# A change to a kernel

A Trainium2 kernel in raw Bass. Each change is traced through the code before it is run; then its result is given, and at the end why.

## The inputs

From the reference program:

~~~python
D_MODEL = 1024
BATCH = 1
SEQ = 128
DEPTH = 1
DEC_BATCH = 1
DEC_SEQ = 512
PAST_LEN = 128
GRID_W = 64
HEAD_DIM = 64
N_Q_HEADS = 8
N_KV_HEADS = 2
GQA_GROUP = N_Q_HEADS // N_KV_HEADS
D_ATTN = N_Q_HEADS * HEAD_DIM
D_KV = N_KV_HEADS * HEAD_DIM
RWKV_HEAD = 64
N_RWKV_HEADS = 8
D_RWKV = N_RWKV_HEADS * RWKV_HEAD
DECAY_LORA = 32
AAA_LORA = 32
GATE_LORA = 96
D_RWKV_IN = 3 * D_RWKV + 2 * DECAY_LORA + 2 * AAA_LORA + GATE_LORA
D_IN = D_ATTN + 2 * D_KV + D_RWKV_IN
D_MIX = D_ATTN + D_RWKV
RWKV_SPLITS = [D_RWKV, 2 * D_RWKV, 3 * D_RWKV, 3 * D_RWKV + 2 * DECAY_LORA, 3 * D_RWKV + 2 * DECAY_LORA + 2 * AAA_LORA]
N_GROUPS = 4
EXPERTS_PER_GROUP = 4
N_EXPERTS = N_GROUPS * EXPERTS_PER_GROUP
TOP_K_FINE = 2
D_EXPERT = 512
Q_BLOCK = 128
ROPE_THETA = 10000.0
NORM_EPS = 1e-6
GN_EPS = 64e-5
DECAY_SCALE = 0.6065306597
kernel_name = 'hymba_gqa_rwkv7_hmoe_diffusion_step'
~~~

The reference program's inputs, by name, type and shape:

~~~text
x_prompt: float32 [1, 128, 1024]
x_sample: float32 [1, 512, 1024]
cache_k: float32 [1, 1, 128, 2, 64]
cache_v: float32 [1, 1, 128, 2, 64]
state_rwkv: float32 [1, 1, 2, 8, 64, 64]
c: float32 [1, 1024]
c_ctx: float32 [1024]
w_mod: float32 [1, 1024, 6144]
b_mod: float32 [1, 6144]
norm1_g: float32 [1, 1024]
norm2_g: float32 [1, 1024]
w_in: float32 [1, 1024, 2528]
mu_shift: float32 [1, 2, 1760]
q_norm_g: float32 [1, 64]
k_norm_g: float32 [1, 64]
w0: float32 [1, 2, 512]
w_lora_up: float32 [1, 2, 32, 512]
a0: float32 [1, 2, 512]
a_lora_up: float32 [1, 2, 32, 512]
g_lora_up: float32 [1, 96, 512]
k_k: float32 [1, 512]
k_a: float32 [1, 512]
r_k: float32 [1, 8, 64]
ln_x_g: float32 [1, 512]
ln_x_b: float32 [1, 512]
w_out: float32 [1, 1024, 1024]
router_c: float32 [1, 1024, 4]
router_c_b: float32 [1, 4]
router_f: float32 [1, 1024, 16]
router_f_b: float32 [1, 16]
exp_gate: float32 [1, 16, 1024, 512]
exp_up: float32 [1, 16, 1024, 512]
exp_down: float32 [1, 16, 512, 1024]
~~~

## The kernel

This version passes the check below. Parts that the changes do not touch are left out, as marked.

~~~python
from contextlib import ExitStack
import numpy as np
import concourse.bass as bass
from concourse import mybir
F32 = mybir.dt.float32
I32 = mybir.dt.int32
ACT = mybir.ActivationFunctionType
ALU = mybir.AluOpType
AX = mybir.AxisListType
P = 128
D = 1024
KT = D // P
T_CTX, T_LAT = 128, 512
T = T_CTX + T_LAT
NTT = T // P
# ... lines 16 to 19 left out
D_QKV = D_ATTN + 2 * D_KV
PAST = 128
D_RWKV = 512
NC4 = D_RWKV // P
LORA_IN = 128
GATE_LORA = 96
NET = 14
C = 64
NCH = T // C
DS = 0.6065306597
LEVELS = 6
NG, EPG, NE = 4, 4, 16
# ... lines 32 to 34 left out
GN_EPS = 64e-5
GRID_W = 64
BIG = 3.0e38
_CONST = {}
# ... lines 39 to 45 stand in the diff
        at += n
    return at
NCONST = _const_cols()
def const_table():
    out = np.zeros((P, NCONST), np.float32)
    def put(name, value):
        a, n = _CONST[name]
        out[:, a:a + n] = np.asarray(value, np.float32).reshape(P, n)
    q = np.arange(P)
    half, pos = q // C, q % C
    put("ident", np.eye(P))
    put("istack", pos[:, None] == np.arange(C)[None])
    put("ones", np.ones((P, P)))
# ... lines 59 to 69 stand in the diff
    tt = np.arange(C)[None]
    put("mstrict", np.stack([tt > s, tt < s], 1))
    put("mincl", np.stack([tt >= s, tt <= s], 1))
    put("mnegincl", -np.stack([tt >= s, tt <= s], 1).astype(np.float32))
    hh = HD // 2
    inv = (10000.0 ** (-np.arange(0, hh, 2, dtype=np.float32) / hh)).astype(np.float32)
    tok = np.arange(T_LAT)
    rc = np.zeros((T_LAT, HD), np.float32)
    rs = np.zeros((T_LAT, HD), np.float32)
# ... lines 79 to 92 left out
class Chain:
    def __init__(self, eng, sem):
        self.eng, self.sem, self.n = eng, sem, 0
    def __call__(self, ins):
        self.n += 1
        ins.then_inc(self.sem, 1)
        self.eng.wait_ge(self.sem, self.n)
def build(nc, x_prompt, x_sample, cache_k, cache_v, state_rwkv, c, c_ctx, w_mod, b_mod, norm1_g, norm2_g, w_in,
# ... lines 101 to 104 left out
    with ctx:
        phase_sems = []
        def sem(name):
            one = nc.alloc_semaphore(name)
            phase_sems.append(one)
            return one
        top = [0]
        arena = ctx.enter_context(nc.sbuf_tensor("arena", [P, 53000], F32))
        ps = ctx.enter_context(nc.psum_tensor("ps", [P, 8, 512], F32))
        def view(at, *shape):
            n = int(np.prod(shape))
            assert at + n <= 53000, (at, n)
            v = arena[:, at:at + n]
            if len(shape) == 1:
                return v
            names = "abcdef"[:len(shape)]
            return v.rearrange("p (%s) -> p %s" % (" ".join(names), " ".join(names)), **dict(zip(names, shape)))
        def take(*shape):
            v = view(top[0], *shape)
            top[0] += int(np.prod(shape))
            return v
        const = take(NCONST)
        def cst(name, *shape):
            a, n = _CONST[name]
            v = const[:, a:a + n]
            if len(shape) < 2:
                return v
            names = "abcdef"[:len(shape)]
# ... lines 133 to 139 stand in the diff
        mu = take(2, NET)
        mu_c0 = take(NET)
        w0v, a0v = take(2, NC4), take(2, NC4)
        kkv, kav, ka1v, rkv, lngv, lnbv = (take(NC4) for _ in range(6))
# ... lines 144 to 155 left out
        CB = top[0]
        rws = view(CB, NET, T)
        qkv = view(CB + NET * T, NTT, D_QKV)
        R = CB + NET * T + NTT * D_QKV
# ... lines 160 to 163 left out
        at = R
# ... lines 165 to 177 left out
        ld_const, ld_x, ld_small, ld_ring0, ld_ring1, ld_ring2 = (
            sem(n) for n in ("ld_const", "ld_x", "ld_small", "ld_ring0", "ld_ring1", "ld_ring2"))
        ld_ring = [ld_ring0, ld_ring1, ld_ring2]
        ring_used, lora_zero, cond_ready, cond_sig = sem("ring_used"), sem("lora_zero"), sem("cond_ready"), sem("cond_sig")
        mu_ready = sem("mu_ready")
        modrow_mm, modrow_ok, bc_mm, bc_ok = sem("modrow_mm"), sem("modrow_ok"), sem("bc_mm"), sem("bc_ok")
        ld_bg = sem("ld_bg")
        ssq_ok, var_ok, std_ok, h_ok, hT_mm, hT_ok = (sem(n) for n in ("ssq_ok", "var_ok", "std_ok", "h_ok", "hT_mm", "hT_ok"))
        qkv_mm, q_ok, kv_ok, rw_mm, raw_ok, shift_ok = (sem(n) for n in ("qkv_mm", "q_ok", "kv_ok", "rw_mm", "raw_ok", "shift_ok"))
        st_cv, raw_zero = sem("st_cv"), sem("raw_zero")
        dve1, act1, pool1 = sem("dve1"), sem("act1"), sem("pool1")
# ... lines 189 to 210 left out
        with nc.Block() as block:
# ... lines 212 to 230 left out
            def _(act):
# ... lines 232 to 252 left out
                for j in range(4):
                    for cc in range(2):
                        act.wait_ge(bc_mm, n + 1)
                        dst = (shift1 if j < 2 else gain1)[:, cc, 512 * (j % 2):512 * (j % 2 + 1)]
# ... lines 257 to 280 left out
            def _(dve):
# ... lines 282 to 284 left out
                for z in range(2):
                    for m, lo, hi in ((P, 0, NET - 1), (GATE_LORA, NET - 1, NET)):
                        ins = dve.tensor_tensor(mu_c0[0:m, lo:hi], mu_c0[0:m, lo:hi], mu[0:m, z, lo:hi], ALU.subtract)
# ... lines 288 to 318 left out
                for e in range(NET):
                    m = P if e < NET - 1 else GATE_LORA
                    dve.wait_ge(raw_ok, e + 1)
                    r_, o = raw[0:m, e % 2, :], rws[0:m, e, :]
                    for k, off in ((0, 0), (1, 2)):
                        for (a, b), base in (((0, T_CTX), 0), ((T_CTX, T), T_CTX + 1)):
                            ins = dve.scalar_tensor_tensor(o[:, a:b], r_[:, base + off:base + off + b - a],
# ... lines 326 to 389 left out
        at = R
# ... lines 391 to 409 left out
        with nc.Block() as block:
# ... lines 411 to 425 left out
            def _(dve):
# ... lines 427 to 432 left out
                for tt in range(NTT):
# ... lines 434 to 452 left out
                    for k in range(4):
                        ins = dve.tensor_tensor(o4[:, :, k, :], x4[:, :, k ^ 1, :],
# ... lines 455 to 476 left out
            def _(act):
# ... lines 478 to 488 left out
                for n, (tt, h) in enumerate(units + [(0, 0)]):
# ... lines 490 to 497 left out
                    if n >= 1:
# ... lines 499 to 503 left out
                        act.activation(probT[:, m % 2, 0:wm],
                                       ps[:, 4:6, :].rearrange("p b n -> p (b n)")[:, 0:wm], ACT.Copy).then_inc(pt_ok, 1)
                for tt in range(NTT):
                    act.wait_ge(aT_mm, tt + 1)
                    act.activation(attnT[:, :, tt * P:(tt + 1) * P], ps[:, tt % 2, :].rearrange("p (j t) -> p j t", t=P),
                                   ACT.Copy).then_inc(aT_ok, 1)
# ... lines 510 to 573 left out
        chm = view(R, 2, 4, NC4, T)
        bonus = view(R + 8 * NC4 * T, NC4, T)
        at = R + 9 * NC4 * T
        t_cs, t_csm, t_e, t_em, t_ei, t_kd, t_b, t_x, t_rk = (view(at + i * T, T) for i in range(9)); at += 9 * T
# ... lines 578 to 583 stand in the diff
             "lact_ok", "wl_mm", "sig_ok", "kk_ok", "ksq_ok", "n_mm", "n_ok", "nstd_ok", "rk_ok", "bo_mm", "bo_ok",
             "cs_ok", "csm_ok", "exps_ok", "ops_done", "st_bo", "dve3", "act3"))
        def two_banks(b, m=P):
# ... lines 587 to 589 left out
        with nc.Block() as block:
# ... lines 591 to 596 left out
            def _(pe):
                pe.wait_ge(lact_ok, 1)
                n = 0
                for c4 in range(NC4):
                    for j in range(4):
                        if n >= 2:
                            pe.wait_ge(sig_ok, n - 1)
                        for hf in range(2):
                            mm = pe.matmul(ps[:, 2 * (n % 2) + hf, 0:T // 2], lorabd[:, j, c4 * P:(c4 + 1) * P],
# ... lines 606 to 611 stand in the diff
                        pe.wait_ge(n_ok, c4)
                    for hf in range(2):
                        mm = pe.matmul(ps[:, 4 + hf, 0:T // 2], blockones, ksq[:, c4, hf * T // 2:(hf + 1) * T // 2], start=True, stop=True)
                    mm.then_inc(n_mm, 1)
                    pe.wait_ge(rk_ok, c4 + 1)
# ... lines 617 to 622 left out
            def _(act):
# ... lines 624 to 627 left out
                for c4 in range(NC4):
                    for j in range(4):
                        act.wait_ge(wl_mm, n + 1)
                        dst = chm[:, j % 2, B_ if j < 2 else K_, c4, :]
# ... lines 632 to 637 stand in the diff
                for c4 in range(NC4):
                    for z in (1, 0):
                        act.wait_ge(csm_ok, n + 1)
                        act.activation(t_e, t_cs, ACT.Exp, scale=-DS)
                        act.activation(t_em, t_csm, ACT.Exp, scale=-DS)
                        act.activation(t_ei, t_cs, ACT.Exp, scale=DS)
                        last = C - 1 if z == 0 else 0
                        act.activation(pc_all[:, z, c4, :], t_cs.rearrange("p (c t) -> p c t", t=C)[:, :, last],
                                       ACT.Exp, scale=-DS).then_inc(exps_ok, 1)
                        n += 1
            @block.vector
            def _(dve):
                ch = Chain(dve, dve3)
                for c4 in range(NC4):
# ... lines 652 to 656 left out
                    dve.scalar_tensor_tensor(t_rk, rws[:, c4, :], rkv[:, c4:c4 + 1], rws[:, 4 + c4, :], ALU.mult, ALU.mult).then_inc(rk_ok, 1)
# ... lines 658 to 660 left out
                    dve.tensor_tensor(halves(bonus[:, c4, :]), two_banks(6), halves(rws[:, 8 + c4, :]), ALU.mult).then_inc(bo_ok, 1)
# ... lines 662 to 664 left out
                dve.wait_ge(sig_ok, 4 * NC4)
                n = 0
                for c4 in range(NC4):
                    kk, r_, k_ = chm[:, 0, A_, c4, :], rws[:, c4, :], rws[:, 4 + c4, :]
                    for z in (1, 0):
# ... lines 670 to 685 left out
                        dve.tensor_tensor(chm[:, z, B_, c4, :], t_b, t_ei, ALU.mult)
                        dve.tensor_tensor(chm[:, z, K_, c4, :], t_kd, t_ei, ALU.mult)
                        dve.tensor_tensor(chm[:, z, R_, c4, :], r_, t_e, ALU.mult)
                        ch(dve.tensor_tensor(chm[:, z, A_, c4, :], kk, t_em, ALU.mult))
                        n += 1
        with nc.Block() as block:
# ... lines 692 to 737 stand in the diff
            f = t0 // C
            return eng.snap((i + f) * size), eng.snap((i * -1 + (f + n - 1)) * size)
# ... lines 740 to 746 stand in the diff
                sp.wait_ge(so_ok, 1)
                for z in range(2):
                    for p in range(2):
                        sp.dma_start(new_state[0, 0, z].rearrange("(j p) v k -> p v j k", p=2)[p], rows(stage_out[:, z], p)).then_inc(st_state, 16)
# ... lines 751 to 940 stand in the diff
                        dve.wait_ge(si_mm, 1)
                        dve.tensor_copy(S, ps[:, 6:8, 0:NC4 * C].rearrange("p z (j n) -> p z j n", j=NC4)).then_inc(si_ok, 1)
                    with dve.Fori(0, n) as i:
# ... lines 944 to 983 stand in the diff
        catT = view(CB, 2 * NC4, T)
        h2T = catT
# ... lines 986 to 1011 stand in the diff
        mxc, m2c, gsum, m1f, m2f, e2 = (small_view(NTT) for _ in range(6))
        eqc, ghot, expc, lsel, eq1, hot1, l2, hot2 = (small_view(NTT, 4) for _ in range(8))
        prod = small_view(NTT, NE)
# ... lines 1015 to 1019 left out
        (ld_ring20, ld_ring21, ld_ring22, ld_in5, ld_rows5, used2, mr_mm, mr_ok, mb_mm, mb_ok, gm_ok, gsq_ok, gv_ok,
         gs_ok, yn_ok, yT_mm, g_mm, cat_ok, mix_mm, x2_ok, ss_ok, v2_ok, sd2_ok, h2_ok, h2T_mm, h2T_ok, lg_mm, lgs_ok,
         ec_ok, ex_ok, d2_ok, e2_ok, m_ok, rank_mm, slot_ok, scattered, dve5, act5) = (sem(n) for n in (
# ... lines 1023 to 1028 left out
        with nc.Block() as block:
            @block.sync
            def _(sp):
                for n, src in enumerate(chunk2):
                    if n >= 3:
                        sp.wait_ge(used2, n - 2)
                    sp.dma_start(ring2[:, n % 3], src.rearrange("(k p) n -> p k n", p=P)).then_inc(ld_ring2[n % 3], 16)
# ... lines 1036 to 1046 left out
            def _(act):
# ... lines 1048 to 1058 left out
                act.activation(yn, yacc, ACT.Square).then_inc(gsq_ok, 1)
# ... lines 1060 to 1062 left out
                for j in range(8):
                    for cc in range(2):
                        act.wait_ge(mb_mm, n + 1)
                        act.activation(mods2[j // 2][:, cc, 512 * (j % 2):512 * (j % 2 + 1)], ps[:, 6 + n % 2, :], ACT.Copy).then_inc(mb_ok, 1)
                        n += 1
                ch = Chain(act, act5)
                for tt in range(NTT):
                    act.wait_ge(x2_ok, tt + 1)
                    ins = act.activation(ps[:, 4:6, :], xs2[:, tt, :].rearrange("p (b n) -> p b n", b=2), ACT.Square, accum_out=ssq[:, tt:tt + 1])
                    ins.then_inc(ss_ok, 1)
# ... lines 1073 to 1075 left out
                for tt in range(NTT):
                    act.wait_ge(h2T_mm, tt + 1)
                    b = 2 * (tt % 2)
                    act.activation(h2T[:, :, tt * P:(tt + 1) * P],
                                   ps[:, b:b + 2, :].rearrange("p b (k t) -> p (b k) t", t=P), ACT.Copy).then_inc(h2T_ok, 1)
# ... lines 1081 to 1159 left out
            def _(dve):
# ... lines 1161 to 1163 left out
                ya = yacc.rearrange("p a b c -> p (a b) c")
# ... lines 1165 to 1232 left out
                for g in range(NG):
                    ins = dve.tensor_tensor(p4[:, :, g, :], logits[:, :, NG + 4 * g:NG + 4 * g + 4],
# ... lines 1235 to 1246 left out
                for E_, hot in ((E1, hot1), (E2, hot2)):
                    for g in range(NG):
                        ins = dve.tensor_tensor(E_[:, :, 4 * g:4 * g + 4], hot, ghot[:, :, g:g + 1].to_broadcast([P, NTT, 4]), ALU.mult)
# ... lines 1250 to 1269 left out
        at = CB
# ... lines 1271 to 1412 left out
        with nc.Block() as block:
# ... lines 1414 to 1431 left out
            def _(sp):
                for tt in range(NTT):
                    sp.wait_ge(y7, tt + 1)
                    dst = y_prompt[0] if tt == 0 else y_sample[0, (tt - 1) * P:tt * P, :]
# ... lines 1436 to 1460 left out
~~~

## The check

Each version is built for the chip and then run in the instruction-level simulator with its race detector on. The run must end, and the outputs must be finite and agree with the reference within bounds. A version can fail by a data race, a semaphore race, a deadlock, NaN or inf, wrong values, a read of memory that it has not written, or a refusal by the build. The simulator fills memory that was never written with NaN and refuses most reads of bytes that still belong to an earlier tile. The race detector takes semaphore waits and drains, with what follows from them, as order. Queue order serves between TensorE's matmuls and transposes, except in the row-tile case below; on another engine it does not order a compute instruction's write after an earlier compute instruction's read, whatever the distance. It also counts as data races, when nothing orders them, two engines on one PSUM bank and 32-partition quadrant, reads included; two matmuls from different row tiles of one tiling mode into one bank and quadrant; and two Pool instructions in which different Q7 cores both read or both write the same 16 partitions, the cores being counted from each operand's start partition. A wait on an engine's compute instruction covers its earlier compute instructions. Most reads of SBUF or PSUM bytes last written under another tensor's name are refused, padding included.

## Change 1, to the kernel above

~~~diff
--- before.py
+++ after.py
@@ -39,7 +39,7 @@
 def _const_cols():
     at = 0
     for name, n in (("ident", P), ("istack", C), ("ones", P), ("blockones", P), ("stricttri", P),
-                    ("levels", 2 * LEVELS * P), ("mstrict", 2 * C), ("mincl", 2 * C), ("mnegincl", 2 * C),
+                    ("levels", 2 * LEVELS * C), ("mstrict", 2 * C), ("mincl", 2 * C), ("mnegincl", 2 * C),
                     ("rope_c", 4 * HD), ("rope_s", 4 * HD), ("scanmask", T), ("sel", 2 * P),
                     ("prio", 4), ("tile_iota", NT)):
         _CONST[name] = (at, n)
@@ -59,11 +59,11 @@
     same = half[:, None] == half[None]
     put("blockones", same)
     put("stricttri", q[:, None] < q[None])
-    s, t = pos[:, None], pos[None]
-    lev = np.zeros((P, 2, LEVELS, P))
+    s, t = pos[:, None], np.arange(C)[None]
+    lev = np.zeros((P, 2, LEVELS, C))
     for j in range(LEVELS):
         m = 2 ** j
-        near = same & (s // (2 * m) == t // (2 * m)) & (s // m != t // m)
+        near = (s // (2 * m) == t // (2 * m)) & (s // m != t // m)
         lev[:, 0, j] = -1.0 * (near & (t > s))
         lev[:, 1, j] = -1.0 * (near & (t < s))
     put("levels", lev)
@@ -133,7 +133,7 @@
             return v.rearrange("p (%s) -> p %s" % (" ".join(names), " ".join(names)), **dict(zip(names, shape)))
         ident, istack, ones, blockones = cst("ident"), cst("istack"), cst("ones"), cst("blockones")
         stricttri = cst("stricttri")
-        levels = cst("levels", 2, LEVELS, P)
+        levels = cst("levels", 2, LEVELS, C)
         mstrict, mincl, mnegincl = cst("mstrict", 2, C), cst("mincl", 2, C), cst("mnegincl", 2, C)
         rope_c, rope_s = cst("rope_c", 4, HD), cst("rope_s", 4, HD)
         scanmask, sel = cst("scanmask"), cst("sel", 2, P)
@@ -578,6 +578,8 @@
         ksq = view(at, NC4, T)
         assert at + NC4 * T <= 53000, at
         A_, R_, B_, K_ = range(4)
+        vt = view(CB + NET * T, NCH, NC4, C)
+        vt_mm, vt_ok = sem("vt_mm"), sem("vt_ok")
         lora_in, gate_in = rws[:, 12, :], rws[:, 13, :]
         (lact_ok, wl_mm, sig_ok, kk_ok, ksq_ok, n_mm, n_ok, nstd_ok, rk_ok, bo_mm, bo_ok, cs_ok, csm_ok, exps_ok,
          ops_done, st_bo, dve3, act3) = (sem(n) for n in (
@@ -606,6 +608,17 @@
                                            lora_in[:, hf * T // 2:(hf + 1) * T // 2], start=True, stop=True)
                         mm.then_inc(wl_mm, 1)
                         n += 1
+                for ch_i in range(NCH):
+                    b = 2 * (ch_i % 2)
+                    if ch_i >= 2:
+                        pe.wait_ge(vt_ok, ch_i - 1)
+                    else:
+                        pe.wait_ge(sig_ok, 4 * NC4)
+                    for j in range(NC4):
+                        for p in range(2):
+                            r_ = slice(64 * p, 64 * p + 64)
+                            mm = pe.matmul(ps[r_, b, j * C:(j + 1) * C], rws[r_, 8 + j, ch_i * C:(ch_i + 1) * C], istack[r_, :], start=True, stop=True)
+                    mm.then_inc(vt_mm, 1)
                 for c4 in range(NC4):
                     pe.wait_ge(ksq_ok, c4 + 1)
                     if c4 >= 1:
@@ -632,6 +645,9 @@
                         bias = (w0v if j < 2 else a0v)[:, j % 2, c4:c4 + 1]
                         act.activation(halves(dst), two_banks(2 * (n % 2)), ACT.Sigmoid, bias=bias).then_inc(sig_ok, 1)
                         n += 1
+                for ch_i in range(NCH):
+                    act.wait_ge(vt_mm, ch_i + 1)
+                    act.activation(vt[:, ch_i], ps[:, 2 * (ch_i % 2), 0:NC4 * C].rearrange("p (j n) -> p j n", j=NC4), ACT.Copy).then_inc(vt_ok, 1)
                 act.wait_ge(n_ok, NC4)
                 act.activation(ksq, ksq, ACT.Sqrt).then_inc(nstd_ok, 1)
                 n = 0
@@ -692,46 +708,51 @@
             @block.gpsimd
             def _(pool):
                 nc.clear_and_free_semaphores(phase_sems)
-        BDC = NC4 * P
-        bdin = view(CB, 2, 5, NC4, P)
-        at = CB + NET * T
-        yacc = view(at, NCH, NC4, C); at += NCH * NC4 * C
+        at = CB
+        bdin = view(at, 2, 2, NC4, P); at += 4 * NC4 * P
+        ari = view(at, 2, NC4, 3, C); at += 6 * NC4 * C
+        ars = view(at, 2, 2, NC4, C); at += 4 * NC4 * C
+        assert at <= CB + 8 * T
+        at = CB + NET * T + NCH * NC4 * C
         S = view(at, 2, NC4, C); at += 2 * NC4 * C
         Vc = view(at, 2, NC4, C); at += 2 * NC4 * C
         assert at <= R
         at = R + 8 * NC4 * T
-        LTb = view(at, 2, NC4, P); at += 2 * BDC
-        Lm = view(at, 2, 2, NC4, P)
-        stage_in = view(at, 2, NC4, C)
-        stage_out = view(at + 512, 2, NC4, C)
-        at += 4 * BDC
-        bdout0 = at
-        MTb, RKb, RBb, Ktb, Btb = (view(at + i * 2 * BDC, 2, NC4, P) for i in range(5)); at += 10 * BDC
-        Zb, XTb = view(at, 2, NC4, P), view(at + 2 * BDC, 2, NC4, P); at += 4 * BDC
-        bdout1 = at
-        Xc, XTc, Zc = (view(at + i * 2 * NC4 * C, 2, NC4, C) for i in range(3)); at += 6 * NC4 * C
-        RHc, Uc = Zc, XTc
+        HC = 2 * NC4 * C
+        LTc = view(at, 2, NC4, C); at += HC
+        Lm = view(at, 2, 2, NC4, C); at += 2 * HC
+        MTc, RKc, RBc, Ktc, Btc, Xc, XTc, Zc, Uc, stage_in, stage_out = (view(at + i * HC, 2, NC4, C) for i in range(11))
+        at += 11 * HC
+        yacc = view(at, NCH, NC4, C); at += NCH * NC4 * C
+        RHc = Zc
         assert at <= 53000, at
         N_CTX = T_CTX // C
         spans = ((0, N_CTX, 0), (T_CTX, T_LAT // C, N_CTX))
+        LV = LEVELS - 1
         def sems(*names):
             return [[sem(f"{n}_{d}") for d in ("fwd", "bwd")] for n in names]
-        (bdg, bds, lm_ok, gB, gK, gT, w_mm, xt_mm, xq_mm, rhs_mm, u_mm, y_mm, sn_mm, lt_ok, rb_ok, rk_ok, tr_ok, z_ok,
-         xt_ok, xc_ok, rh_ok, uc_ok, y_ok, s_add, s_ok) = sems(
-            "bd_bkv", "bd_ar", "lm_ok", "gram_b", "gram_k", "gram_t", "w_mm", "xt_mm", "xq_mm", "rhs_mm", "u_mm",
-            "y_mm", "sn_mm", "lt_ok", "rb_ok", "rk_ok", "tr_ok", "z_ok", "xt_ok", "xc_ok", "rh_ok", "uc_ok", "y_ok",
-            "s_add", "s_ok")
+        (bdg, bds, lm_ok, xt1_ok, gB, gK, lg_mm4, w_mm, xt_mm, xq_mm, rhs_mm, u_mm, y_mm, sn_mm, lt_ok, rb_ok, rk_ok,
+         vc_ok, x1_tmp, x1_ok, z_ok, xt_ok, xc_ok, rh_ok, uc_ok, y_ok, s_add, s_ok) = sems(
+            "bd_bk", "ar_seq", "lm_ok", "xt1_ok", "gram_b", "gram_k", "gram_l", "w_mm", "xt_mm", "xq_mm", "rhs_mm", "u_mm",
+            "y_mm", "sn_mm", "lt_ok", "rb_ok", "rk_ok", "vc_ok", "x1_tmp", "x1_ok", "z_ok", "xt_ok", "xc_ok", "rh_ok",
+            "uc_ok", "y_ok", "s_add", "s_ok")
         zero4, half_ok, ld_state, st_state, so_mm, si_mm, so_ok, si_ok = (sem(n) for n in (
             "zero4", "half_ok", "ld_state", "st_state", "state_out_mm", "state_in_mm", "state_out_ok", "state_in_ok"))
-        GB, GK, GT, GV = 0, 1, 2, 3
+        settled = sem("settled")
+        GB, GK = 0, 2
+        W4, X4 = 4, 6
         def start_counts(eng, *pairs):
             for pair in pairs:
                 for one in pair:
                     eng.nop().then_inc(one, 1)
-        def quarter(bank, first=0):
-            return ps[:, bank, first:first + NC4 * C].rearrange("p (j n) -> p j n", j=NC4)
-        def diag(v, p):
-            return v[64 * p:64 * p + 64, :, 64 * p:64 * p + 64]
+        def settle(eng):
+            eng.nop().then_inc(settled, 1)
+        def quarter(bank):
+            return ps[:, bank, 0:NC4 * C].rearrange("p (j n) -> p j n", j=NC4)
+        def gram(bank, k):
+            return ps[:, bank:bank + 2, 0:6 * C].rearrange("p b (j n) -> p b j n", j=2)[:, :, :, k * C:(k + 1) * C]
+        def by2(v):
+            return v.rearrange("p (b j) n -> p b j n", b=2)
         def rows(v, p):
             return v[64 * p:64 * p + 64]
         def chunks(eng, i, t0, n, size=C):
@@ -740,7 +761,6 @@
         with nc.Block() as block:
             @block.sync
             def _(sp):
-                sp.wait_ge(so_mm, 1)
                 for z in range(2):
                     for p in range(2):
                         sp.dma_start(rows(stage_in[:, z], p), state_rwkv[0, 0, z].rearrange("(j p) v k -> p v j k", p=2)[p]).then_inc(ld_state, 16)
@@ -751,190 +771,156 @@
                 sp.wait_ge(st_state, 64)
             @block.gpsimd
             def _(pool):
-                pool.memset(view(CB, 10 * BDC), 0.0).then_inc(zero4, 1)
-                pool.memset(LTb, 0.0).then_inc(zero4, 1)
-                pool.memset(view(bdout0, bdout1 - bdout0), 0.0).then_inc(zero4, 1)
+                pool.memset(bdin, 0.0).then_inc(zero4, 1)
+                pool.tensor_copy(ari[:, :, :, 2, :].rearrange("p z j n -> p (z j) n"), istack.unsqueeze(1).to_broadcast([P, 2 * NC4, C])).then_inc(zero4, 1)
                 pool.memset(S, 0.0).then_inc(zero4, 1)
                 pool.memset(yacc, 0.0).then_inc(zero4, 1)
-                pool.wait_ge(zero4, 5)
-                start_counts(pool, bdg, bds, lm_ok)
+                pool.wait_ge(zero4, 4)
+                start_counts(pool, bdg, bds, lm_ok, xt1_ok)
                 for t0, n, s0 in spans:
-                    if t0:
-                        pool.wait_ge(st_state, 64)
-                        pool.wait_ge(si_mm, 1)
                     with pool.Fori(0, n) as i:
                         s = i + s0
                         tok = chunks(pool, i, t0, n)
                         for z in range(2):
-                            pool.wait_ge(gT[z], s + 1)
+                            pool.wait_ge(gK[z], s + 1)
+                            pool.wait_ge(lg_mm4[z], s + 1)
                             for p in range(2):
+                                settle(pool)
                                 r_ = slice(64 * p, 64 * p + 64)
-                                pool.tensor_copy(bdin[r_, z, 2:4, :, 64 * p:64 * p + 64].rearrange("p a j t -> p (a j) t"),
-                                                 chm[r_, z, 2:4, :, bass.ds(tok[z], C)].rearrange("p a j t -> p (a j) t"))
-                                ins = pool.tensor_copy(diag(bdin[:, z, 4], p), rws[r_, 8:12, bass.ds(tok[z], C)])
-                                if p == 0:
-                                    ins.then_inc(half_ok, 1)
-                                    pool.wait_ge(half_ok, s * 4 + z + 1)
+                                ins = pool.tensor_copy(bdin[r_, z, :, :, 64 * p:64 * p + 64].rearrange("p a j t -> p (a j) t"),
+                                                       chm[r_, z, 2:4, :, bass.ds(tok[z], C)].rearrange("p a j t -> p (a j) t"))
+                                ins.then_inc(half_ok, 1)
+                                pool.wait_ge(half_ok, s * 4 + 2 * z + p + 1)
+                            settle(pool)
+                            for a in range(2):
+                                ins = pool.tensor_copy(ari[:, z, :, a, :], chm[:, z, a, :, bass.ds(tok[z], C)])
                             ins.then_inc(bdg[z], 1)
-                            pool.wait_ge(bdg[z], s + 2)
-                        def level(z, j):
+                        def level(z, l):
                             pool.wait_ge(lt_ok[z], s + 2)
-                            pool.wait_ge(w_mm[z], s * LEVELS + max(j - 1, 0) + 1)
-                            pool.tensor_tensor(Lm[:, z, j % 2], LTb[:, z], levels[:, z, j].unsqueeze(1).to_broadcast([P, NC4, P]),
+                            pool.wait_ge(w_mm[z], s * LV + max(l - 2, 0) + 1)
+                            pool.tensor_tensor(Lm[:, z, l % 2], LTc[:, z], levels[:, z, l].unsqueeze(1).to_broadcast([P, NC4, C]),
                                                ALU.mult).then_inc(lm_ok[z], 1)
-                        for j in range(2):
+                        for z in range(2):
+                            pool.wait_ge(lt_ok[z], s + 2)
+                            pool.tensor_tensor(XTc[:, z], LTc[:, z], levels[:, z, 0].unsqueeze(1).to_broadcast([P, NC4, C]), ALU.mult).then_inc(xt1_ok[z], 1)
+                            level(z, 1)
+                            pool.wait_ge(xt1_ok[z], s * 2 + 2)
+                            pool.tensor_tensor(XTc[:, z], XTc[:, z], istack.unsqueeze(1).to_broadcast([P, NC4, C]), ALU.add).then_inc(xt1_ok[z], 1)
+                        for l in range(2, LEVELS):
                             for z in range(2):
-                                level(z, j)
-                        pool.wait_ge(lm_ok[1], s * LEVELS + 2 + 1)
-                        for z in range(2):
-                            pool.wait_ge(y_mm[z], s + 1)
-                            for p in range(2):
-                                r_ = slice(64 * p, 64 * p + 64)
-                                ins = pool.tensor_copy(bdin[r_, z, 0:2, :, 64 * p:64 * p + 64].rearrange("p a j t -> p (a j) t"),
-                                                       chm[r_, z, 0:2, :, bass.ds(tok[z], C)].rearrange("p a j t -> p (a j) t"))
-                                if p == 0:
-                                    ins.then_inc(half_ok, 1)
-                                    pool.wait_ge(half_ok, s * 4 + z + 3)
-                            ins.then_inc(bds[z], 1)
-                            pool.wait_ge(bds[z], s + 2)
-                        for j in range(2, LEVELS):
-                            for z in range(2):
-                                level(z, j)
+                                level(z, l)
+                                if l == 2:
+                                    pool.wait_ge(y_mm[z], s + 1)
+                                    settle(pool)
+                                    pool.tensor_copy(ars[:, z].rearrange("p a j t -> p (a j) t"),
+                                                     chm[:, z, 0:2, :, bass.ds(tok[z], C)].rearrange("p a j t -> p (a j) t")).then_inc(bds[z], 1)
             @block.tensor
             def _(pe):
-                pe.wait_ge(zero4, 5)
-                start_counts(pe, gB, gK, gT, w_mm, xt_mm, xq_mm, rhs_mm, u_mm, y_mm, sn_mm)
+                pe.wait_ge(zero4, 4)
+                start_counts(pe, gB, gK, lg_mm4, w_mm, xt_mm, xq_mm, rhs_mm, u_mm, y_mm, sn_mm)
+                def product(bank, z, terms):
+                    settle(pe)
+                    for j in range(NC4):
+                        for k, (lhs, rhs) in enumerate(terms):
+                            for p in range(2):
+                                r_ = rhs if rhs is istack else rhs[:, j]
+                                mm = pe.matmul(ps[64 * p:64 * p + 64, bank + z, j * C:(j + 1) * C], rows(lhs[:, j], p), rows(r_, p),
+                                               start=(k == 0), stop=(k == len(terms) - 1))
+                    return mm
                 for t0, n, s0 in spans:
                     if t0:
                         for z in range(2):
                             pe.wait_ge(s_ok[z], s0 + 1)
-                            for p in range(2):
-                                for j in range(NC4):
-                                    mm = pe.matmul(ps[64 * p:64 * p + 64, 4 + z, j * C:(j + 1) * C], rows(S[:, z, j], p), rows(istack, p), start=True, stop=True)
+                            mm = product(W4, z, [(S[:, z], istack)])
                         mm.then_inc(so_mm, 1)
                         pe.wait_ge(ld_state, 64)
                         pe.wait_ge(y_ok[0], s0 + 1)
                         pe.wait_ge(y_ok[1], s0 + 1)
                         for z in range(2):
-                            for p in range(2):
-                                for j in range(NC4):
-                                    mm = pe.matmul(ps[64 * p:64 * p + 64, 6 + z, j * C:(j + 1) * C], rows(stage_in[:, z, j], p), rows(istack, p), start=True, stop=True)
+                            mm = product(X4, z, [(stage_in[:, z], istack)])
                         mm.then_inc(si_mm, 1)
                         pe.wait_ge(so_ok, 1)
                         pe.wait_ge(si_ok, 1)
                     with pe.Fori(0, n) as i:
                         s = i + s0
-                        tok = chunks(pe, i, t0, n)
                         for z in range(2):
                             prev = s if z == 0 else s + 1
                             pe.wait_ge(bdg[z], s + 2)
-                            ar = [chm[:, z, 0:2, j, bass.ds(tok[z], C)] for j in range(NC4)]
                             pe.wait_ge(rb_ok[1 - z], prev + 1)
+                            for bank, a, free, done in ((GB, 0, rb_ok, gB), (GK, 1, rk_ok, gK)):
+                                pe.wait_ge(free[1 - z], prev + 1)
+                                for j in range(NC4):
+                                    mm = pe.matmul(ps[:, bank + j // 2, (j % 2) * 3 * C:(j % 2 + 1) * 3 * C], bdin[:, z, a, j],
+                                                   ari[:, z, j].rearrange("p a n -> p (a n)"), start=True, stop=True)
+                                mm.then_inc(done[z], 1)
+                            pe.wait_ge(s_ok[z], s + 1)
+                            settle(pe)
                             for j in range(NC4):
-                                mm = pe.matmul(ps[:, GB, j * P:(j + 1) * P], bdin[:, z, B_, j], ar[j], start=True, stop=True)
-                            mm.then_inc(gB[z], 1)
-                            pe.wait_ge(rk_ok[1 - z], prev + 1)
-                            for j in range(NC4):
-                                mm = pe.matmul(ps[:, GK, j * P:(j + 1) * P], bdin[:, z, K_, j], ar[j], start=True, stop=True)
-                            mm.then_inc(gK[z], 1)
-                            pe.wait_ge(tr_ok[1 - z], prev + 1)
-                            for j in range(NC4):
-                                pe.matmul(ps[:, GT, j * C:(j + 1) * C], bdin[:, z, K_, j], istack, start=True, stop=True)
-                            for j in range(NC4):
-                                pe.matmul(ps[:, GT, 256 + j * C:256 + (j + 1) * C], bdin[:, z, B_, j], istack, start=True, stop=True)
-                            for j in range(NC4):
-                                mm = pe.matmul(ps[:, GV, j * C:(j + 1) * C], bdin[:, z, 4, j], istack, start=True, stop=True)
-                            mm.then_inc(gT[z], 1)
-                        for l in range(LEVELS):
+                                for p in range(2):
+                                    mm = pe.matmul(ps[64 * p:64 * p + 64, W4 + z, j * C:(j + 1) * C], rows(ari[:, z, j, 0], p),
+                                                   rows(bdin[:, z, 0, j], p)[:, 64 * p:64 * p + 64], start=True, stop=True)
+                            mm.then_inc(lg_mm4[z], 1)
+                        for l in range(1, LEVELS):
                             for z in range(2):
-                                pe.wait_ge(lm_ok[z], s * LEVELS + l + 2)
-                                if l == 0:
-                                    pe.wait_ge(s_ok[z], s + 1)
+                                pe.wait_ge(lm_ok[z], s * LV + l + 1)
+                                if l == 1:
+                                    pe.wait_ge(x1_ok[z], s + 2)
                                 else:
-                                    pe.wait_ge(xt_ok[z], s * LEVELS + l + 1)
-                                if l >= 2:
-                                    pe.wait_ge(xc_ok[z], s * 4 + (l - 1) + 1)
-                                for j in range(NC4):
-                                    mm = pe.matmul(ps[:, 4 + z, j * C:(j + 1) * C], Lm[:, z, l % 2, j],
-                                                   istack if l == 0 else Xc[:, z, j], start=True, stop=True)
-                                mm.then_inc(w_mm[z], 1)
+                                    pe.wait_ge(xt_ok[z], s * LV + l)
+                                    pe.wait_ge(xc_ok[z], s * (LV - 1) + l)
+                                product(W4, z, [(Lm[:, z, l % 2], Xc[:, z])]).then_inc(w_mm[z], 1)
                             for z in range(2):
-                                pe.wait_ge(z_ok[z], s * LEVELS + l + 2)
-                                if 1 <= l < LEVELS - 1:
-                                    if l == 1:
-                                        pe.wait_ge(y_ok[z], s + 1)
-                                    for j in range(NC4):
-                                        mm = pe.matmul(ps[:, 6 + z, j * C:(j + 1) * C], XTb[:, z, j], Zc[:, z, j], start=True, stop=True)
-                                    mm.then_inc(xq_mm[z], 1)
-                                for j in range(NC4):
-                                    mm = pe.matmul(ps[:, 4 + z, j * C:(j + 1) * C], Zb[:, z, j],
-                                                   istack if l == 0 else XTc[:, z, j], start=True, stop=True)
-                                mm.then_inc(xt_mm[z], 1)
+                                pe.wait_ge(z_ok[z], s * LV + l + 1)
+                                if l == 1:
+                                    pe.wait_ge(xt1_ok[z], s * 2 + 3)
+                                    pe.wait_ge(y_ok[z], s + 1)
+                                if l < LEVELS - 1:
+                                    product(X4, z, [(XTc[:, z], Zc[:, z])]).then_inc(xq_mm[z], 1)
+                                product(W4, z, [(Zc[:, z], XTc[:, z])]).then_inc(xt_mm[z], 1)
                         for z in range(2):
                             pe.wait_ge(bds[z], s + 2)
                             pe.wait_ge(rk_ok[z], s + 2)
-                            pe.wait_ge(tr_ok[z], s + 2)
-                            pe.wait_ge(xc_ok[z], s * 4 + 4 + 1)
-                            for j in range(NC4):
-                                pe.matmul(ps[:, 6 + z, j * C:(j + 1) * C], bdin[:, z, A_, j], S[:, z, j], start=True, stop=False)
-                                mm = pe.matmul(ps[:, 6 + z, j * C:(j + 1) * C], MTb[:, z, j], Vc[:, z, j], start=False, stop=True)
-                            mm.then_inc(rhs_mm[z], 1)
+                            pe.wait_ge(vc_ok[z], s + 2)
+                            pe.wait_ge(xc_ok[z], s * (LV - 1) + LV)
+                            product(X4, z, [(ars[:, z, 0], S[:, z]), (MTc[:, z], Vc[:, z])]).then_inc(rhs_mm[z], 1)
                         for z in range(2):
                             pe.wait_ge(rh_ok[z], s + 2)
-                            pe.wait_ge(xt_ok[z], s * LEVELS + LEVELS + 1)
-                            for j in range(NC4):
-                                mm = pe.matmul(ps[:, 4 + z, j * C:(j + 1) * C], XTb[:, z, j], RHc[:, z, j], start=True, stop=True)
-                            mm.then_inc(u_mm[z], 1)
+                            pe.wait_ge(xt_ok[z], s * LV + LV + 1)
+                            product(W4, z, [(XTc[:, z], RHc[:, z])]).then_inc(u_mm[z], 1)
                         for z in range(2):
                             pe.wait_ge(uc_ok[z], s + 2)
-                            pe.wait_ge(rb_ok[z], s + 2)
-                            for j in range(NC4):
-                                out = ps[:, 6 + z, j * C:(j + 1) * C]
-                                pe.matmul(out, bdin[:, z, R_, j], S[:, z, j], start=True, stop=False)
-                                pe.matmul(out, RKb[:, z, j], Vc[:, z, j], start=False, stop=False)
-                                mm = pe.matmul(out, RBb[:, z, j], Uc[:, z, j], start=False, stop=True)
-                            mm.then_inc(y_mm[z], 1)
-                            for j in range(NC4):
-                                out = ps[:, 4 + z, j * C:(j + 1) * C]
-                                pe.matmul(out, Ktb[:, z, j], Vc[:, z, j], start=True, stop=False)
-                                mm = pe.matmul(out, Btb[:, z, j], Uc[:, z, j], start=False, stop=True)
-                            mm.then_inc(sn_mm[z], 1)
+                            product(X4, z, [(ars[:, z, 1], S[:, z]), (RKc[:, z], Vc[:, z]), (RBc[:, z], Uc[:, z])]).then_inc(y_mm[z], 1)
+                            product(W4, z, [(Ktc[:, z], Vc[:, z]), (Btc[:, z], Uc[:, z])]).then_inc(sn_mm[z], 1)
             @block.scalar
             def _(act):
-                act.wait_ge(zero4, 5)
-                start_counts(act, tr_ok, xt_ok, uc_ok)
+                act.wait_ge(zero4, 4)
+                start_counts(act, vc_ok, xt_ok, uc_ok)
                 for t0, n, s0 in spans:
                     if t0:
                         act.wait_ge(so_mm, 1)
                         act.activation(stage_out, ps[:, 4:6, 0:NC4 * C].rearrange("p z (j n) -> p z j n", j=NC4), ACT.Copy).then_inc(so_ok, 1)
                     with act.Fori(0, n) as i:
                         s = i + s0
+                        chunk = chunks(act, i, t0, n, 1)
                         for z in range(2):
-                            act.wait_ge(gT[z], s + 2)
-                            for p in range(2):
-                                act.activation(diag(Ktb[:, z], p), rows(quarter(GT), p), ACT.Copy)
-                                act.activation(diag(Btb[:, z], p), rows(quarter(GT, 256), p), ACT.Copy, scale=-1.0)
-                            act.activation(Vc[:, z], quarter(GV), ACT.Copy).then_inc(tr_ok[z], 1)
-                        for l in range(LEVELS):
+                            act.wait_ge(sn_mm[z], s + 1)
+                            act.activation(Vc[:, z], vt[:, bass.ds(chunk[z], 1)].squeeze(1), ACT.Copy).then_inc(vc_ok[z], 1)
+                        for l in range(1, LEVELS):
                             for z in range(2):
-                                act.wait_ge(xt_mm[z], s * LEVELS + l + 2)
-                                if l < LEVELS - 1:
-                                    act.activation(XTc[:, z], quarter(4 + z), ACT.Copy)
-                                act.activation(diag(XTb[:, z], 0), rows(quarter(4 + z), 0), ACT.Copy)
-                                act.activation(diag(XTb[:, z], 1), rows(quarter(4 + z), 1), ACT.Copy).then_inc(xt_ok[z], 1)
+                                act.wait_ge(xt_mm[z], s * LV + l + 1)
+                                act.activation(XTc[:, z], quarter(W4 + z), ACT.Copy).then_inc(xt_ok[z], 1)
                         for z in range(2):
                             act.wait_ge(u_mm[z], s + 2)
-                            act.activation(Uc[:, z], quarter(4 + z), ACT.Copy).then_inc(uc_ok[z], 1)
+                            act.activation(Uc[:, z], quarter(W4 + z), ACT.Copy).then_inc(uc_ok[z], 1)
             @block.vector
             def _(dve):
-                dve.wait_ge(zero4, 5)
-                start_counts(dve, lt_ok, rb_ok, rk_ok, z_ok, xc_ok, rh_ok, y_ok, s_add, s_ok)
-                def eye(v, p=None):
-                    m = istack if p is None else rows(istack, p)
-                    return m.unsqueeze(1).to_broadcast([P if p is None else 64, NC4, C])
+                dve.wait_ge(zero4, 4)
+                start_counts(dve, lt_ok, rb_ok, rk_ok, x1_tmp, x1_ok, z_ok, xc_ok, rh_ok, y_ok, s_add, s_ok)
+                eye = istack.unsqueeze(1).to_broadcast([P, NC4, C])
                 def masked(dst, src, m):
-                    for p in range(2):
-                        ins = dve.tensor_tensor(diag(dst, p), rows(src, p), rows(m, p).unsqueeze(1).to_broadcast([64, NC4, C]), ALU.mult)
+                    mb = m.unsqueeze(1).to_broadcast([P, 2, C])
+                    for b in range(2):
+                        ins = dve.tensor_tensor(by2(dst)[:, b], src[:, b], mb, ALU.mult)
                     return ins
                 for t0, n, s0 in spans:
                     if t0:
@@ -944,40 +930,38 @@
                         s = i + s0
                         chunk = chunks(dve, i, t0, n, 1)
                         for z in range(2):
-                            g1 = ps[:, GB, :].rearrange("p (j a t) -> p j a t", a=2, t=C)
-                            g2 = ps[:, GK, :].rearrange("p (j a t) -> p j a t", a=2, t=C)
                             dve.wait_ge(gB[z], s + 2)
-                            dve.wait_ge(lm_ok[z], s * LEVELS + 1)
-                            for p in range(2):
-                                ins = dve.tensor_copy(diag(LTb[:, z], p), rows(g1[:, :, 0], p))
-                            ins.then_inc(lt_ok[z], 1)
-                            masked(RBb[:, z], g1[:, :, 1], mnegincl[:, z]).then_inc(rb_ok[z], 1)
+                            dve.wait_ge(lm_ok[z], s * LV + 1)
+                            dve.tensor_copy(by2(LTc[:, z]), gram(GB, 0)).then_inc(lt_ok[z], 1)
+                            masked(RBc[:, z], gram(GB, 1), mnegincl[:, z])
+                            dve.tensor_scalar(by2(Btc[:, z]), gram(GB, 2), -1.0, None, ALU.mult).then_inc(rb_ok[z], 1)
                             dve.wait_ge(gK[z], s + 2)
-                            masked(MTb[:, z], g2[:, :, 0], mstrict[:, z])
-                            masked(RKb[:, z], g2[:, :, 1], mincl[:, z]).then_inc(rk_ok[z], 1)
-                        for l in range(LEVELS):
+                            masked(MTc[:, z], gram(GK, 0), mstrict[:, z])
+                            masked(RKc[:, z], gram(GK, 1), mincl[:, z])
+                            dve.tensor_copy(by2(Ktc[:, z]), gram(GK, 2)).then_inc(rk_ok[z], 1)
+                            dve.wait_ge(lg_mm4[z], s + 2)
+                            dve.tensor_tensor(Xc[:, z], quarter(W4 + z), levels[:, 1 - z, 0].unsqueeze(1).to_broadcast([P, NC4, C]), ALU.mult).then_inc(x1_tmp[z], 1)
+                            dve.wait_ge(x1_tmp[z], s + 2)
+                            dve.tensor_tensor(Xc[:, z], Xc[:, z], eye, ALU.add).then_inc(x1_ok[z], 1)
+                        for l in range(1, LEVELS):
                             for z in range(2):
-                                dve.wait_ge(w_mm[z], s * LEVELS + l + 2)
-                                if l < LEVELS - 1:
-                                    dve.tensor_tensor((Xc if l == 0 else Zc)[:, z], quarter(4 + z), eye(0), ALU.add)
-                                for p in range(2):
-                                    ins = dve.tensor_tensor(diag(Zb[:, z], p), rows(quarter(4 + z), p), eye(0, p), ALU.add)
-                                ins.then_inc(z_ok[z], 1)
-                            if 1 <= l < LEVELS - 1:
+                                dve.wait_ge(w_mm[z], s * LV + l + 1)
+                                dve.tensor_tensor(Zc[:, z], quarter(W4 + z), eye, ALU.add).then_inc(z_ok[z], 1)
+                            if l < LEVELS - 1:
                                 for z in range(2):
-                                    dve.wait_ge(xq_mm[z], s * 4 + l + 1)
-                                    dve.tensor_copy(Xc[:, z], quarter(6 + z)).then_inc(xc_ok[z], 1)
+                                    dve.wait_ge(xq_mm[z], s * (LV - 1) + l + 1)
+                                    dve.tensor_copy(Xc[:, z], quarter(X4 + z)).then_inc(xc_ok[z], 1)
                         for z in range(2):
                             dve.wait_ge(rhs_mm[z], s + 2)
-                            dve.tensor_copy(RHc[:, z], quarter(6 + z)).then_inc(rh_ok[z], 1)
+                            dve.tensor_copy(RHc[:, z], quarter(X4 + z)).then_inc(rh_ok[z], 1)
                         for z in range(2):
                             dve.wait_ge(y_mm[z], s + 2)
                             dve.wait_ge(y_ok[z], s + 1)
-                            dve.wait_ge(y_ok[1 - z], (s if z == 0 else s + 1) + 1)
+                            dve.wait_ge(y_ok[1 - z], s + 1 + z)
                             ya = yacc[:, bass.ds(chunk[z], 1)].squeeze(1)
-                            dve.tensor_tensor(ya, ya, quarter(6 + z), ALU.add).then_inc(y_ok[z], 1)
+                            dve.tensor_tensor(ya, ya, quarter(X4 + z), ALU.add).then_inc(y_ok[z], 1)
                             dve.wait_ge(sn_mm[z], s + 2)
-                            dve.tensor_tensor(S[:, z], S[:, z], quarter(4 + z), ALU.add).then_inc(s_add[z], 1)
+                            dve.tensor_tensor(S[:, z], S[:, z], quarter(W4 + z), ALU.add).then_inc(s_add[z], 1)
                             dve.wait_ge(s_add[z], s + 2)
                             pc_ = pc_all[:, z, :, bass.ds(chunk[z], 1)].to_broadcast([P, NC4, C])
                             dve.tensor_tensor(S[:, z], S[:, z], pc_, ALU.mult).then_inc(s_ok[z], 1)
@@ -986,26 +970,24 @@
         bmodA, g2row = view(CB + 8 * T, 4, 512), view(CB + 8 * T + 2048, D)
         assert 8 * T + 2048 + D <= 13 * T
         bmodB = lorabd
-        modrow2 = view(CB + NET * T + NCH * NC4 * C, 2, 512)
+        modrow2 = view(CB + NET * T + 2 * D, 2, 512)
         at = R
         bonus2 = view(at, NC4, T)
         yn = view(at + NC4 * T, NCH, NC4, C)
         h2 = view(at, NTT, D); at += NTT * D
         ring2 = view(at, 3, KT, 512); at += 3 * KT * 512
         gate1, shift2, gain2 = (view(at + i * 2 * D, 2, D) for i in range(3)); at += 6 * D
-        tmp5 = view(at, 2, D)
-        at5 = at + 2 * D
         XS = 53000 - NTT * D
         xs2 = view(XS, NTT, D)
         gate2 = view(XS - 2 * D, 2, D)
-        assert at + NTT * 0 <= XS - 2 * D, (at, XS)
+        assert at <= XS - 2 * D, (at, XS)
         tmp5 = view(CB + NET * T, 2, D)
         free0 = _CONST["levels"][0] + 0
         lv = [free0]
         def small_view(*shape):
             v = view(lv[0], *shape)
             lv[0] += int(np.prod(shape))
-            assert lv[0] <= free0 + 2 * LEVELS * P
+            assert lv[0] <= _CONST["scanmask"][0]
             return v
         gmean, gvar = small_view(NCH * NC4), small_view(NCH * NC4)
         logits = small_view(NTT, NG + NE)
~~~

### Trace

1. Hunks in order.
 - Constants: `levels` goes from 2·6·128 to 2·6·64 columns, so `CB` and `R` move down by 768 words.
 - Phase 3: new `vt` at `CB + NET * T`, filled by PE (banks 0 and 2) and ScalarE, with `vt_mm`, `vt_ok`.
 - Phase 4 layout: smaller `bdin`, new `ari`, `ars`, compact tiles, own `stage_in`/`stage_out`, and `yacc` moved behind them.
 - Phase 4 semaphores: `lg_mm4`, `xt1_ok`, `vc_ok`, `x1_tmp`, `x1_ok`, `settled`. Banks: GB=0..1, GK=2..3, W4=4..5, X4=6..7.
 - All five engine programs of phase 4 are rewritten, with level 0 formed directly.
 - Phase 5: `modrow2` moves, the first `tmp5` goes, and the small views may run to `scanmask`.

2. `levels`. `pos` already folds both halves, so dropping `same` leaves the 64-wide block for each half. The small views gain room: 768 + 384 + 512 = 1664 words up to `scanmask`, against 1536 before. `sel`, `prio` and `tile_iota` stay beyond it.

3. `vt`. Chunks 0 and 1 wait `sig_ok` 16, so banks 0..3 are evacuated. Chunk 2 waits `vt_ok` 1, which frees bank 0; chunk 9 waits 8, which frees bank 2. The two p halves write partitions 0..63 and 64..127, so different row tiles never meet in a quadrant. ScalarE does its ten copies before `n_ok`, and PE's norm matmuls follow in bank 4. No cycle appears. `vt` takes 2560 of qkv's 3840 words; `S` and `Vc` follow to 3584, inside `assert at <= R`.

4. Pool. `zero4` has four increments and every engine waits 4. For s=0, `half_ok` waits are 1, 2, 3, 4; for s=9 they end at 40. Does the half copy starting at partition 64 share partitions with the earlier 128-partition `ari` copy through other cores? The `half_ok` wait after p=0 covers the earlier Pool instructions, so that closes. The step from p=1 to `ari` is likewise waited.

5. Level counts, LV=5. `lm_ok` starts at 1 and gains 5 a chunk; PE waits `s * LV + l + 1`, thus 2..6 at s=0. Lm slot l%2: l=3 waits `w_mm` 2, which is the l=1 product. `xt1_ok` reaches 2 after the multiply and 3 after the add; PE waits 3 at l=1. `xc_ok` waits at l=2..5 are 2..5, matching four copies. `xq_mm` waits are l+1 for l=1..4. `z_ok` and `xt_ok` agree, ending at 6 for s=0.

6. PSUM in phase 4. Gram B writes six 64-column blocks per bank, 384 of 512. Reuse waits `rb_ok`/`rk_ok`, both attached to the last reader. `lg_mm4` writes W4+z only after `s_ok[z]`, the last reader of the prior `sn_mm`. W4 then passes through `x1_ok`, `z_ok`, `xt_ok` in turn; X4 through `y_ok`, `xc_ok`, `rh_ok`. Within `product`, each half keeps one row tile across its terms.

7. SBUF reuse in phase 4. Pool overwrites `XTc` after `lt_ok` s+2; DVE gave that after waiting `sn_mm` of the prior chunk, which covers PE's `u_mm` reads. `Vc` waits `sn_mm` s+1. `ars` waits `y_mm` s+1. `RHc` shares `Zc`, written after `rhs_mm`, which covers PE's earlier Zc reads. `stage_in` is separate now, so dropping `sp.wait_ge(so_mm, 1)` harms nothing.

8. Values. `ari` holds A, R and the stacked identity, so one Gram gives LT, RB and B transposed. `lg` gives A^T B, the transpose of LT, and `levels[:, 1 - z, 0]` is the transposed mask. The sign on `Btc` matches the removed `scale=-1.0`.

9. Where does `yacc` lie in phase 5? Its start is R + 8·4·640 + 512 + 1024 + 11·512 = R + 27648, and its end R + 30208. R is CB + 8960 + 3840. CB is at least the constants, 576 + 768 + 384 + 512 + 640 + 256 + 4 = 3140, plus 82 for the printed `take` lines. So R ≥ 16022 and yacc's end ≥ 46230.

10. Phase 5 fixes `XS` = 53000 − 5120 = 47880, and `gate2` occupies 45832..47880. So `yacc` overlaps `gate2` for every possible R. Could yacc lie entirely above `gate2`, missing it? That would only put it inside xs2. If `lorabd` (4·512 = 2048 words, used as persistent storage through `bmodB = lorabd`) is also taken below CB, R ≥ 18070, yacc ends at 48278 or later, and `xs2[:, 0]` is hit too. The lines that place `lorabd` are left out. The old yacc at `CB + NET * T` met neither buffer.

11. Is yacc still live then? Phase 5 prints `act.activation(yn, yacc, ACT.Square)` and `ya = yacc.rearrange(...)` on DVE. The names `gm_ok`, `gsq_ok`, `gv_ok`, `gs_ok`, `yn_ok` suggest mean, square, variance, root, then a DVE normalisation reading `ya`; those lines are left out. The assertion `at <= XS - 2 * D` covers only the views from R up to `gain2`, ending at R + 23552; nothing asserts yacc against `gate2` or `xs2`.

12. Is the overwrite ordered? ScalarE's `mods2` evacuations come after its own Square and print only `act.wait_ge(mb_mm, n + 1)`. The `gate2` write would be among them if it is one of the four `mods2` tiles, as its size suggests. No printed wait ties it to DVE's last read of `ya`. The residual load into `xs2` had no reason to wait for yacc either, since they were disjoint; its lines are left out. An early load would write xs2 while yacc is being read. A hidden order through PE or DVE could still close this, and no printed line gives one.

13. Other phase 5 moves: `tmp5` covers 0..2048 past `CB + NET * T` and `modrow2` 2048..3072, disjoint. `vt`, `S` and `Vc` are dead there.

14. Weighing. The recurrence itself traces cleanly. The new place of `yacc` collides with `gate2`, and very likely `xs2`, in a phase that still reads `yacc`, with no printed wait between reader and writer. The likeliest first report is a data race in phase 5; wrong values would follow behind it. A pass would need hidden waits after the normalisation to order both writers.

Verdict before the run: it fails with a data race (chance of passing: 27 in 100).

### Result

The version failed with a data race.

~~~text
RaceCondition: Single-core race (core 0)
WRITE(arena) without proper synchronization with prior op READ(arena) which is DVE instruction #881, but this WRITE is only synchronized with DVE instructions through #880. The current op is SDMA packets on HWDGE queue of Activation (qActDynamicHW) engines 0,1,2,3,4,5,6,7,8,9,10,11,12,13,14,15 (#45 on engine 0).
Prior Instruction I-5283 : DVE TensorReduce out=[dt.float32@arena_set+576:[[53000, 128], [1, 40]]] in=[dt.float32@arena_set+46689:[[53000, 128], [64, 40], [1, 64]]] op=AluOpType.add axis=AxisListType.X  update:S[dve5]++1
Current Instruction I-4786 : ACT DMACopy out=[dt.float32@arena_set+47880:[[53000, 128], [1, 1024]]] in=[dt.float32@in_x_prompt_dram_set:[[1024, 128], [1, 1024]]] queue=qActDynamicHW mode=Copy oob_is_err=True cce_op=AluOpType.bypass single_packet=False ant_dge_precooked=True  update:S[ld_in5]+=16
~~~

## Trying a fix

Steps 10 to 12 found it: the message's DVE read starts at yacc, 46689, so R is 19041; yacc ends at 49249. The DMA writes xs2[:, 0] at 47880. Moving yacc behind eleven tiles caused this. It needs the gap between gain2's end, 42593, and gate2's start, 45832.

~~~diff
--- before.py
+++ after.py
@@ -722,7 +722,9 @@
         LTc = view(at, 2, NC4, C); at += HC
         Lm = view(at, 2, 2, NC4, C); at += 2 * HC
-        MTc, RKc, RBc, Ktc, Btc, Xc, XTc, Zc, Uc, stage_in, stage_out = (view(at + i * HC, 2, NC4, C) for i in range(11))
-        at += 11 * HC
-        yacc = view(at, NCH, NC4, C); at += NCH * NC4 * C
+        MTc, RKc, RBc = (view(at + i * HC, 2, NC4, C) for i in range(3)); at += 3 * HC
+        y_at = at
+        yacc = view(y_at, NCH, NC4, C); at += NCH * NC4 * C
+        Ktc, Btc, Xc, XTc, Zc, Uc, stage_in, stage_out = (view(at + i * HC, 2, NC4, C) for i in range(8))
+        at += 8 * HC
         RHc = Zc
         assert at <= 53000, at
@@ -981,5 +983,5 @@
         xs2 = view(XS, NTT, D)
         gate2 = view(XS - 2 * D, 2, D)
-        assert at <= XS - 2 * D, (at, XS)
+        assert at <= y_at and y_at + NCH * NC4 * C <= XS - 2 * D, (at, y_at, XS)
         tmp5 = view(CB + NET * T, 2, D)
         free0 = _CONST["levels"][0] + 0
~~~

Three tiles before yacc put it at R + 23552, so it fills 42593 to 45153, clear of gain2, gate2 and xs2; the new assertion holds both bounds. Phase 4 still ends at 49249, and its other tiles are dead in phase 5. A left-out view in that gap, or a fault in the rewritten phase 4 that only a value comparison shows, remains the risk. The detector already passed phase 4 at least up to this point, which favours a pass. Chance of passing: 82 in 100.

The patched version passed the check.

The pass confirms that `yacc` at 42593..45153 no longer meets the load into `xs2`; the patched version was not run on a chip. The patch cures the fault by placement alone, adds no wait and gives up no part of the change. The assertion was not tested alone. "It needs the gap" says too much: `yacc` back at `CB + NET * T` with `vt` moved behind `ksq`, ending at 52961, would also fit the printed layouts if `modrow2` went back behind `yacc` as well, since its new place at 2048..3072 past `CB + NET * T` would overlap `yacc`'s 0..2560. That layout was not run.

## Why change 1 failed

The rule comes from the check's message: a DMA's write must be ordered after a compute instruction's earlier read of the same bytes, by a wait or a drain. Before the change the `x_prompt` load needed no such order, because `yacc` began at `CB + NET * T`, far below `XS`. On a chip the load could replace scan results before they are reduced or normalised: the Trainium skill's overview calls unsynchronised access to the same memory a real hazard.

The trace in hindsight. The forecast before the run was right. Steps 9 to 12 decided it: `yacc` at R + 27648, still read in phase 5, and an `xs2` load that "had no reason to wait for yacc". The result settles the doubt about `xs2` and the hidden load. The reported reader is a TensorReduce into offset 576, where `gmean` starts.

Step 10 is false in "overlaps `gate2` for every possible R": the printed assertions permit R up to 21640 (the one after `ksq` is the tightest), and from R = 20232 `yacc` would clear `gate2`, as the step's next lines half concede. At 19041 the overlap with `gate2` is real, 46689..47880; whether it races is not shown, and the patched version lacks it. Steps 11 and 12 rested on left-out lines for DVE's reads and the load.

Four smaller slips change nothing. Step 3 puts PE's norm matmuls in bank 4, but `ps[:, 4 + hf, 0:T // 2]` writes banks 4 and 5. Step 1 says all five phase 4 programs are rewritten, but sync's only loses one wait. Step 4 says every engine waits for `zero4`, but sync does not. Step 6 calls `s_ok[z]` the last reader of `sn_mm`'s bank, but that reader is the add that signals `s_add`, and `s_ok` comes from the later multiply, which waits for it.

To carry over. When a layout change moves a buffer that a later phase still reads, compare its new address range with every view which that phase writes, those counted down from the top of memory included. Where a view overlaps it, either move one of them or make sure that every write into the view, by a DMA or by an engine, is ordered after the last read of the buffer.
